# A change to a kernel

A Trainium2 kernel in Tile for eight cores. Each change is traced through the code before it is run; then its result is given, and at the end why.

## The inputs

From the reference program:

~~~python
D_MODEL = 1024
BATCH = 1
SEQ = 1024
DEPTH = 1
HEAD_DIM = 64
MLA_HEADS = 8
MLA_Q_RANK = 256
MLA_KV_RANK = 128
MLA_NOPE_DIM = 64
MLA_ROPE_DIM = 32
MLA_V_DIM = HEAD_DIM
ROPE_THETA = 10000.0
DIL_HEADS = 8
DIL_PAIRS = ((128, 1), (512, 4), (2048, 16))
DIL_BLOCK = 128
DIL_WIDTH = DIL_HEADS * HEAD_DIM
MLA_WIDTH = MLA_HEADS * MLA_V_DIM
MIX_WIDTH = MLA_WIDTH + DIL_WIDTH
IN_SPLITS = (MLA_Q_RANK, MLA_KV_RANK, MLA_ROPE_DIM, DIL_WIDTH, DIL_WIDTH, DIL_WIDTH)
IN_WIDTH = sum(IN_SPLITS)
D_FF = 2816
CONV_WIDTH = 3
Q_BLOCK = 128
DN_ALPHA = (2.0 * DEPTH) ** 0.25
DN_BETA = (8.0 * DEPTH) ** -0.25
LN_EPS = 1e-5
RMS_EPS = 1e-6
kernel_name = "hybrid_mla_dilated_swa_convffn_deepnorm"
_drawn_inputs = setup_float32
def setup_float32(seed: int = 0) -> dict:
    key = jax.random.key(0)
    ks = jax.random.split(key, 17)
    f32 = jnp.float32
    x = jax.random.normal(ks[0], (BATCH, SEQ, D_MODEL), f32)
    col_scale = jnp.concatenate([jnp.ones((IN_WIDTH - DIL_WIDTH,), f32),
                                 jnp.full((DIL_WIDTH,), DN_BETA, f32)])
    w_in = jax.random.normal(ks[1], (D_MODEL, IN_WIDTH), f32) * D_MODEL ** -0.5 * col_scale
    g_cq = 1.0 + 0.02 * jax.random.normal(ks[2], (MLA_Q_RANK,), f32)
    g_ckv = 1.0 + 0.02 * jax.random.normal(ks[3], (MLA_KV_RANK,), f32)
    w_uq = jax.random.normal(ks[4], (MLA_Q_RANK, MLA_HEADS, MLA_NOPE_DIM + MLA_ROPE_DIM), f32) * MLA_Q_RANK ** -0.5
    w_uk = jax.random.normal(ks[5], (MLA_KV_RANK, MLA_HEADS, MLA_NOPE_DIM), f32) * MLA_KV_RANK ** -0.5
    w_uv = jax.random.normal(ks[6], (MLA_KV_RANK, MLA_HEADS, MLA_V_DIM), f32) * MLA_KV_RANK ** -0.5 * DN_BETA
    w_o = jax.random.normal(ks[7], (MIX_WIDTH, D_MODEL), f32) * MIX_WIDTH ** -0.5 * DN_BETA
    ln1_g = 1.0 + 0.02 * jax.random.normal(ks[8], (D_MODEL,), f32)
    ln1_b = 0.02 * jax.random.normal(ks[9], (D_MODEL,), f32)
    w_up = jax.random.normal(ks[10], (D_MODEL, 2 * D_FF), f32) * D_MODEL ** -0.5 * DN_BETA
    conv_w = jax.random.normal(ks[11], (CONV_WIDTH, 2 * D_FF), f32) * CONV_WIDTH ** -0.5
    conv_b = 0.01 * jax.random.normal(ks[12], (2 * D_FF,), f32)
    w_down = jax.random.normal(ks[13], (D_FF, D_MODEL), f32) * D_FF ** -0.5 * DN_BETA
    ln2_g = 1.0 + 0.02 * jax.random.normal(ks[14], (D_MODEL,), f32)
    ln2_b = 0.02 * jax.random.normal(ks[15], (D_MODEL,), f32)
    return {"x": x, "w_in": w_in, "g_cq": g_cq, "g_ckv": g_ckv, "w_uq": w_uq,
            "w_uk": w_uk, "w_uv": w_uv, "w_o": w_o, "ln1_g": ln1_g, "ln1_b": ln1_b,
            "w_up": w_up, "conv_w": conv_w, "conv_b": conv_b, "w_down": w_down,
            "ln2_g": ln2_g, "ln2_b": ln2_b}
def setup_float32(seed=0):
    import zlib
    import numpy as np
    out = dict(_drawn_inputs(seed))
    spreads = {}
    factors = {'g_cq': 8.0,
     'g_ckv': 8.0,
     'ln1_g': 8.418,
     'ln1_b': 8.096,
     'conv_b': 27.479,
     'ln2_g': 23.723,
     'ln2_b': 23.681}
    for name, (base, spread) in spreads.items():
        noise = np.random.default_rng([zlib.crc32(name.encode()), seed]).standard_normal(out[name].shape)
        drawn = base * np.exp(spread * noise) if base else spread * noise
        out[name] = __import__('jax').numpy.asarray(drawn.astype(out[name].dtype))
    for name, factor in factors.items():
        out[name] = (out[name] * factor).astype(out[name].dtype)
    return out
def setup_inputs():
    return {k: jnp.asarray(v).astype(jnp.bfloat16) for k, v in setup_float32(0).items()}
~~~

## The kernel

This version passes the check below. Lines that stand in the diff are not repeated here, as marked.

~~~python
import math
from contextlib import ExitStack
import numpy as np
from concourse import bass, mybir
AX = ("core_a", "core_b", "hbm")
S = 1024
D = 1024
# ... lines 8 to 13 stand in the diff
BF = mybir.dt.bfloat16
F16 = mybir.dt.float16
F32 = mybir.dt.float32
ACT = mybir.ActivationFunctionType
ALU = mybir.AluOpType
AXL = mybir.AxisListType
def input_shard_spec():
    return {
        "w_uq": (None, AX, None),
        "w_uk": (None, AX, None),
        "w_uv": (None, AX, None),
    }
def _tables():
    q = np.arange(128)[:, None]
    k = np.arange(128)[None, :]
    t1 = np.zeros((8, 128, 8, 128), np.float32)
    for dlt in range(8):
        d = 128 * dlt + q - k
        c = ((d >= 0) & (d <= 128)).astype(np.float32)
        c += (d >= 0) & (d % 4 == 0) & (d <= 512)
        c += (d >= 0) & (d % 16 == 0)
        lc = np.where(c > 0, np.log(np.maximum(c, 1.0)), NEG)
        for h in range(8):
            t1[h, :, 7 - dlt, :] = np.where(c > 0, lc - 2.0 ** -(h + 1) * d, NEG)
    t2 = t1[:, :, ::-1, :].transpose(0, 3, 2, 1)
    tri = np.where(q >= k, 0.0, NEG)
    eye = np.eye(128)
    con = np.concatenate([eye, tri, tri.T], 1).astype(np.float16)
    fr = 10000.0 ** (-np.arange(16) / 16.0)
# ... lines 43 to 49 stand in the diff
            sel[p, 2 * (p - 1) + e, e] = 1.0
    return (
        np.ascontiguousarray(t1.reshape(8, 128, 1024)).astype(np.float16),
        np.ascontiguousarray(t2.reshape(8, 128, 1024)).astype(np.float16),
        con,
        cs,
        rp,
        sel,
    )
def kernel(tc, ins, outs):
    nc = tc.nc
    out = outs[0]
    x = ins["x"]
    w_in = ins["w_in"]
    t1n, t2n, conn, csn, rpn, seln = _tables()
    t1d = nc.inline_tensor(t1n, name="t1tab")
    t2d = nc.inline_tensor(t2n, name="t2tab")
    cond = nc.inline_tensor(conn, name="contab")
    csd = nc.inline_tensor(csn, name="cstab")
    rpd = nc.inline_tensor(rpn, name="rptab")
    seld = nc.inline_tensor(seln, name="seltab")
    with ExitStack() as top:
        cp = top.enter_context(tc.sbuf_pool(name="cp", bufs=1))
        wp = top.enter_context(tc.sbuf_pool(name="wp", bufs=1))
        pid = nc.sync.partition_id()
        gpid = nc.gpsimd.partition_id()
        xo = cp.tile([128, D], BF, name="xo")
        nc.sync.dma_start(out=xo[:], in_=x[0, bass.ds(pid * 128, 128), :])
        con = cp.tile([128, 384], F16, name="con")
        nc.scalar.dma_start(out=con[:], in_=cond[:, :])
        ident = con[:, 0:128]
        triS = con[:, 128:256]
        triT = con[:, 256:384]
        identb = cp.tile([128, 128], BF, name="identb")
# ... lines 84 to 89 stand in the diff
            ps = att.enter_context(tc.psum_pool(name="ps", bufs=1))
            def ps_big():
                return ps.tile([128, 1024], F32, name="big", tag="big", bufs=2)
            def ps_st(dt=F32, n=512):
                return ps.tile([128, n], dt, name="st", tag="st", bufs=2)
            def ps_o():
                return ps.tile([128, 512], F32, name="o", tag="o", bufs=1)
# ... lines 97 to 110 stand in the diff
                    out=wd[:, :, s, :],
                    in_=w_in[:, bass.ds(pid * 64 + (416 + 512 * s), 64)].rearrange("(k p) n -> p k n", p=128),
                )
            t1 = ap.tile([128, 1024], F16, name="t1")
# ... lines 115 to 133 stand in the diff
            nc.gpsimd.dma_start(out=wq[:, :, 96:112], in_=uq[:, :, 80:96])
            nc.gpsimd.dma_start(out=wq[:, :, 112:128], in_=uq[:, :, 64:80])
# ... lines 136 to 177 stand in the diff
            junk = ap.tile([128, 256], F32, name="junk")
            ss = ap.tile([128, 2], F32, name="ss")
            nc.scalar.activation(junk[:, 0:256], pc[:, 0:256], ACT.Square, scale=1.0 / 16.0, accum_out=ss[:, 0:1])
            nc.scalar.activation(
                junk[:, 0:128], pc[:, 256:384], ACT.Square, scale=1.0 / math.sqrt(128.0), accum_out=ss[:, 1:2]
            )
            rs = ap.tile([128, 2], F32, name="rs")
            nc.gpsimd.tensor_scalar_add(rs[:], ss[:], 1e-6)
            nc.gpsimd.tensor_tensor(rs[:], rs[:], mh[:], op=ALU.pow)
            cn = ap.tile([128, 512], F16, name="cn")
            nc.gpsimd.memset(cn[:, 384:512], 0.0)
            nc.scalar.mul(cn[:, 0:256], pc[:, 0:256], rs[:, 0:1])
            nc.vector.tensor_scalar_mul(cn[:, 256:384], pc[:, 256:384], rs[:, 1:2])
            krt = ap.tile([128, 4, 16], F32, name="krt")
            x1_, x2_ = pc[:, 384:400], pc[:, 400:416]
            co, si = cs[:, 0:16], cs[:, 16:32]
            nc.vector.tensor_tensor(krt[:, 0, :], x1_, co, op=ALU.mult)
            nc.vector.tensor_tensor(krt[:, 1, :], x2_, si, op=ALU.mult)
            nc.vector.tensor_tensor(krt[:, 2, :], x1_, si, op=ALU.mult)
# ... lines 197 to 203 stand in the diff
            for k in range(3):
# ... lines 205 to 217 stand in the diff
            QM = ap.tile([128, S], F16, name="QM")
            KM = ap.tile([128, S], F16, name="KM")
            VM = ap.tile([128, 8, 65], F16, name="VM")
            nc.gpsimd.memset(QD[64:65, :], 0.0)
            nc.gpsimd.memset(KD[64:65, :], 1.0)
            nc.gpsimd.memset(KM[96:97, :], 1.0)
            nc.gpsimd.memset(VD[:, :, 64:65], 1.0)
            nc.gpsimd.memset(VM[:, :, 64:65], 1.0)
            wqk = wd[:, :, 0:2, :].rearrange("p k s n -> p k (s n)")
            for hf in range(2):
# ... lines 228 to 234 stand in the diff
            pv = ps_o()
            for i in range(8):
# ... lines 237 to 243 stand in the diff
                    )
            nc.scalar.copy(VD[:, :, 0:64], pv[:].rearrange("p (i e) -> p i e", i=8))
            oT = cp.tile([128, 8, 128], F16, name="oT")
            oc = ap.tile([128, 8, 128], F16, name="oc")
            negm = ap.tile([128, 16], F16, name="negm")
            mx = ap.tile([128, 8], F32, name="mx")
            jk = ap.tile([128, 1024], F16, name="jk")
            def phase1(QT, KT, kr, i, dil):
                n = 128 * (i + 1)
                sps = ps_big()
                for c0 in range(0, n, 512):
                    c1 = min(n, c0 + 512)
                    last = c1 == n
                    nc.tensor.matmul(
                        sps[:, c0:c1], QT[0:kr, 128 * i : 128 * i + 128], KT[0:kr, c0:c1],
                        start=True, stop=(dil or not last),
                    )
                if dil:
                    nc.vector.tensor_tensor_reduce(
                        out=jk[:, 0:n], in0=sps[:, 0:n], in1=t1[:, 1024 - n : 1024], scale=1.0, scalar=-60000.0,
                        op0=ALU.add, op1=ALU.max, accum_out=mx[:, i : i + 1],
                    )
                    nm = negm[:, i : i + 1]
                    nc.vector.tensor_scalar_mul(nm, mx[:, i : i + 1], -1.0)
                else:
                    nc.tensor.matmul(sps[:, n - 128 : n], ident, triS, start=False, stop=True)
                    nm = negm[:, 8 + i : 9 + i]
                    nc.vector.tensor_reduce(nm, sps[:, 0:n], axis=AXL.X, op=ALU.max, negate=True)
                pm = ps_m()
                nc.tensor.matmul(pm[:], nm.broadcast_to([128, 128]), ident, start=True, stop=True)
                r = 64 if dil else 96
                nc.scalar.copy(QT[r : r + 1, 128 * i : 128 * i + 128], pm[r : r + 1, :])
            def phase2(QT, KT, V1, kr, hf, dil):
                ops = ps_o()
                ov = ops[:, 0:260].rearrange("p (i e) -> p i e", e=65)
                nj = 4 * hf + 4
                for j in range(nj):
                    q0 = max(512 * hf, 128 * j)
                    n = 512 * hf + 512 - q0
                    stp = ps_st()
                    diag = q0 == 128 * j
                    nc.tensor.matmul(
                        stp[:, 0:n], KT[0:kr, 128 * j : 128 * j + 128], QT[0:kr, q0 : q0 + n],
                        start=True, stop=not (dil or diag),
                    )
                    if dil:
                        d0 = q0 - 128 * j
                        nc.tensor.matmul(stp[:, 0:n], ident, t2[:, d0 : d0 + n], start=False, stop=True)
                    elif diag:
                        nc.tensor.matmul(stp[:, 0:128], ident, triT, start=False, stop=True)
                    p = pt.tile([128, 512], F16, name="p")
                    nc.scalar.activation(p[:, 0:n], stp[:, 0:n], ACT.Exp)
                    for i in range(q0 // 128, 4 * hf + 4):
                        c = 128 * i - q0
                        nc.tensor.matmul(
                            ov[:, i - 4 * hf, :], p[:, c : c + 128], V1[:, j, :], start=(j == 0 and i == 4 * hf), stop=(j == nj - 1)
                        )
                rz = pt.tile([128, 4, 1], F32, name="rz", bufs=2)
                nc.vector.reciprocal(rz[:], ov[:, :, 64:65])
                a = 64 if dil else 0
                nc.vector.tensor_tensor(
                    oc[:, 4 * hf : 4 * hf + 4, a : a + 64], ov[:, :, 0:64], rz[:].broadcast_to([128, 4, 64]), op=ALU.mult
                )
                if not dil:
                    tp = ps_st(F16, 512)
# ... lines 309 to 318 stand in the diff
                for k in range(2):
                    nc.tensor.matmul(
                        pq[:], wq[:, k, :], cg[:, 4 * hf : 4 * hf + 4, 128 * k : 128 * k + 128],
                        start=(k == 0), stop=(k == 1),
                    )
                nc.scalar.mul(QM[0:64, sl], pq[0:64, :], SCALE)
                ra = pt.tile([128, 512], F32, name="ra", bufs=1)
                rb = pt.tile([128, 512], F32, name="rb", bufs=1)
                nc.vector.tensor_tensor(ra[64:96, :], pq[64:96, :], rp[64:96, sl], op=ALU.mult)
                nc.vector.tensor_tensor(rb[64:96, :], pq[96:128, :], rp[96:128, sl], op=ALU.mult)
                nc.vector.tensor_tensor(QM[64:96, sl], ra[64:96, :], rb[64:96, :], op=ALU.add)
                pk = ps_st()
                nc.tensor.matmul(pk[:], wkv[:], cg[:, 4 * hf : 4 * hf + 4, 256:384], start=True, stop=True)
                nc.scalar.copy(KM[0:64, sl], pk[0:64, :])
                nc.gpsimd.tensor_copy(
                    KM[64:96, sl].rearrange("p (r t) -> p r t", r=4), cg[64:96, 4 * hf : 4 * hf + 4, 384:512]
                )
            pv2 = ps_o()
            for i in range(8):
                nc.tensor.matmul(
# ... lines 339 to 355 stand in the diff
            mix = ps_big()
            for n in range(2):
                for k in range(8):
                    nc.tensor.matmul(
                        mix[:, 512 * n : 512 * n + 512], mT[:, k, :], wo[:, k, 512 * n : 512 * n + 512],
                        start=(k == 0), stop=(k == 7),
                    )
            r1 = cp.tile([128, D], F32, name="r1")
            st1 = cp.tile([128, 2, 6], F32, name="st1")
            for n in range(2):
                sl = slice(512 * n, 512 * n + 512)
                nc.vector.scalar_tensor_tensor(
                    r1[:, sl], xo[:, sl], ALPHA, mix[:, sl], op0=ALU.mult, op1=ALU.add
                )
                nc.vector.bn_stats(st1[:, n, :], r1[:, sl])
        with ExitStack() as ffn:
# ... lines 372 to 399 stand in the diff
                )
                cc.wait_inc(recv, inc, acquire=[hg[:]])
            x1T = fp.tile([128, 8, 130], BF, name="x1T")
            for k in range(8):
                pst = ps.tile([128, 128], BF, name="tp", tag="u", bufs=6)
                nc.tensor.transpose(pst[:], xn[:, 128 * k : 128 * k + 128], identb[:])
                gk, bk = par2[:, 3 + k : 4 + k], par2[:, 11 + k : 12 + k]
                if k % 2:
                    nc.scalar.activation(x1T[:, k, 2:130], pst[:], ACT.Identity, scale=gk, bias=bk)
                else:
                    nc.vector.tensor_scalar(x1T[:, k, 2:130], pst[:], gk, bk, op0=ALU.mult, op1=ALU.add)
# ... lines 411 to 443 stand in the diff
                    nc.scalar.activation(
                        y[:, s, :], u[:, s, 2:130], ACT.Identity,
                        scale=par1[:, 2, ct : ct + 1], bias=par1[:, 3, ct : ct + 1],
                    )
                    for t in (1, 0):
                        nc.vector.scalar_tensor_tensor(
                            y[:, s, :], u[:, s, t : t + 128], par1[:, t, ct : ct + 1], y[:, s, :],
                            op0=ALU.mult, op1=ALU.add,
                        )
# ... lines 453 to 483 stand in the diff
            nc.sync.dma_start(out=out[0, :, :].rearrange("(r p) n -> p r n", p=128), in_=ya[:])
~~~

## The check

Each version is built for the chip and then run in the instruction-level simulator with its race detector on. The run must end, and the outputs must be finite and agree with the reference within bounds. A version can fail by a data race, a semaphore race, a deadlock, NaN or inf, wrong values, a read of memory that it has not written, or a refusal by the build. The simulator fills memory that was never written with NaN and refuses most reads of bytes that still belong to an earlier tile. Tile gives a tile its slot at its first write; tiles of one tag take their slots in the order in which the code first writes them, while other ready work may be reordered; a deadlock over slots is found when the kernel is built. The race detector takes semaphore waits and drains, with what follows from them, as order. Queue order serves between TensorE's matmuls and transposes, except in the row-tile case below; on another engine it does not order a compute instruction's write after an earlier compute instruction's read, whatever the distance. It also counts as data races, when nothing orders them, two engines on one PSUM bank and 32-partition quadrant, reads included; two matmuls from different row tiles of one tiling mode into one bank and quadrant; and two Pool instructions in which different Q7 cores both read or both write the same 16 partitions, the cores being counted from each operand's start partition. A wait on an engine's compute instruction covers its earlier compute instructions. Most reads of SBUF or PSUM bytes last written under another tensor's name are refused, padding included.

## Change 1, to the kernel above

~~~diff
--- before.py
+++ after.py
@@ -8,6 +8,8 @@
 DFF = 2816
 NT = 8
 NEG = -30000.0
+EARLY = 7
+LAG = 6
 ALPHA = 2.0 ** 0.25
 SCALE = 1.0 / math.sqrt(96.0)
 G8 = [list(range(8))]
@@ -43,7 +45,7 @@
     ang = np.arange(S)[:, None] * fr[None]
     cs = np.concatenate([np.cos(ang), np.sin(ang)], 1).astype(np.float32)
     cT, sT = np.cos(ang).T * SCALE, np.sin(ang).T * SCALE
-    rp = np.concatenate([cT, cT, -sT, sT], 0).astype(np.float32)
+    rp = np.concatenate([cT, cT, -sT, sT], 0).astype(np.float16)
     sel = np.zeros((8, 16, 2), np.float32)
     for p in range(1, 8):
         for e in range(2):
@@ -84,6 +86,33 @@
         nc.vector.tensor_copy(identb[:], ident)
         mh = cp.tile([128, 2], F32, name="mh")
         nc.gpsimd.memset(mh[:], -0.5)
+        eps = cp.tile([128, 1], F32, name="eps")
+        nc.gpsimd.memset(eps[:], 1e-5)
+        gb = cp.tile([128, 4, D], BF, name="gb")
+        par1 = cp.tile([128, 4, 44], F32, name="par1")
+        par2 = cp.tile([128, 19], F32, name="par2")
+        selb = cp.tile([16, 2], BF, name="selb")
+        bz = cp.tile([128, 8], F32, name="bz")
+        stream = []
+        def wload(dst, src):
+            d = nc.sync.dma_start(out=dst, in_=src)
+            if len(stream) >= 3:
+                tc.add_manual_dep(
+                    d.ins, stream[-3].ins.name,
+                    mybir.DependencyInfo(mybir.DependencyClass.Sync, mybir.DependencyReason.DATA),
+                    reason="bounded weight stream",
+                )
+            stream.append(d)
+        def load_chunk(pool, c):
+            wu = pool.tile([128, 8, 2, 256], BF, name=f"wup{c}")
+            for s in range(2):
+                wload(
+                    wu[:, :, s, :],
+                    ins["w_up"][:, DFF * s + 256 * c : DFF * s + 256 * c + 256].rearrange("(k p) n -> p k n", p=128),
+                )
+            wn = pool.tile([128, 2, D], BF, name=f"wdn{c}")
+            wload(wn[:], ins["w_down"][256 * c : 256 * c + 256, :].rearrange("(k p) n -> p k n", p=128))
+            return wu, wn
         with ExitStack() as att:
             ap = att.enter_context(tc.sbuf_pool(name="ap", bufs=1))
             pt = att.enter_context(tc.sbuf_pool(name="pt", bufs=4))
@@ -97,14 +126,11 @@
             def ps_m(dt=F32, n=128):
                 return ps.tile([128, n], dt, name="m", tag="m", bufs=1)
             wc = ap.tile([128, 8, 416], BF, name="wc")
-            nc.sync.dma_start(out=wc[:], in_=w_in[:, 0:416].rearrange("(k p) n -> p k n", p=128))
-            xr = []
-            for i in range(4):
-                t = pt.tile([128, 2, D], BF, name="xr", bufs=2)
+            for s in range(2):
                 nc.sync.dma_start(
-                    out=t[:], in_=x[0, 256 * i : 256 * i + 256, :].rearrange("(t p) n -> p t n", p=128)
-                )
-                xr.append(t)
+                    out=wc[:, 4 * s : 4 * s + 4, :],
+                    in_=w_in[512 * s : 512 * s + 512, 0:416].rearrange("(k p) n -> p k n", p=128),
+                )
             wd = ap.tile([128, 8, 3, 64], BF, name="wd")
             for s in range(3):
                 nc.sync.dma_start(
@@ -115,19 +141,21 @@
             nc.sync.dma_start(out=t1[:], in_=t1d[bass.ds(pid, 1), :, :].rearrange("o p n -> (o p) n"))
             t2 = ap.tile([128, 1024], F16, name="t2")
             nc.sync.dma_start(out=t2[:], in_=t2d[bass.ds(pid, 1), :, :].rearrange("o p n -> (o p) n"))
+            p2 = ap.tile([19, 128], BF, name="p2")
+            nc.scalar.dma_start(out=p2[0:2, :], in_=ins["g_cq"][:].rearrange("(a p) -> a p", p=128))
+            nc.scalar.dma_start(out=p2[2:3, :], in_=ins["g_ckv"][:].rearrange("(a p) -> a p", p=128))
+            nc.scalar.dma_start(out=p2[3:11, :], in_=ins["ln1_g"][:].rearrange("(a p) -> a p", p=128))
+            nc.scalar.dma_start(out=p2[11:19, :], in_=ins["ln1_b"][:].rearrange("(a p) -> a p", p=128))
             cs = ap.tile([128, 32], F32, name="cs")
-            nc.gpsimd.dma_start(out=cs[:], in_=csd[bass.ds(gpid * 128, 128), :])
-            sel = cp.tile([16, 2], F32, name="sel")
-            nc.gpsimd.dma_start(out=sel[:], in_=seld[bass.ds(gpid, 1), :, :].rearrange("o p n -> (o p) n"))
-            selb = cp.tile([16, 2], BF, name="selb")
-            nc.gpsimd.tensor_copy(selb[:], sel[:])
-            p2 = ap.tile([19, 128], BF, name="p2")
-            nc.gpsimd.dma_start(out=p2[0:2, :], in_=ins["g_cq"][:].rearrange("(a p) -> a p", p=128))
-            nc.gpsimd.dma_start(out=p2[2:3, :], in_=ins["g_ckv"][:].rearrange("(a p) -> a p", p=128))
-            nc.gpsimd.dma_start(out=p2[3:11, :], in_=ins["ln1_g"][:].rearrange("(a p) -> a p", p=128))
-            nc.gpsimd.dma_start(out=p2[11:19, :], in_=ins["ln1_b"][:].rearrange("(a p) -> a p", p=128))
-            rp = ap.tile([128, 1024], F32, name="rp")
-            nc.gpsimd.dma_start(out=rp[64:128, :], in_=rpd[:, :])
+            nc.sync.dma_start(out=cs[:], in_=csd[bass.ds(pid * 128, 128), :])
+            gv = ap.tile([1, 4, D], BF, name="gv")
+            for i, nm in enumerate(("ln1_g", "ln1_b", "ln2_g", "ln2_b")):
+                nc.gpsimd.dma_start(out=gv[:, i, :], in_=ins[nm][:].unsqueeze(0))
+            p1 = ap.tile([44, 4, 128], BF, name="p1")
+            nc.gpsimd.dma_start(
+                out=p1[:, 0:3, :], in_=ins["conv_w"][:, :].rearrange("j (t p) -> t j p", p=128)
+            )
+            nc.gpsimd.dma_start(out=p1[:, 3, :], in_=ins["conv_b"][:].rearrange("(t p) -> t p", p=128))
             wq = ap.tile([128, 2, 128], BF, name="wq")
             uq = ins["w_uq"][:, 0, :].rearrange("(k p) n -> p k n", p=128)
             nc.gpsimd.dma_start(out=wq[:, :, 0:96], in_=uq)
@@ -136,42 +164,46 @@
             wkv = ap.tile([128, 128], BF, name="wkv")
             nc.gpsimd.dma_start(out=wkv[:, 0:64], in_=ins["w_uk"][:, 0, :])
             nc.gpsimd.dma_start(out=wkv[:, 64:128], in_=ins["w_uv"][:, 0, :])
-            p1 = ap.tile([44, 4, 128], BF, name="p1")
-            nc.gpsimd.dma_start(
-                out=p1[:, 0:3, :], in_=ins["conv_w"][:, :].rearrange("j (t p) -> t j p", p=128)
-            )
-            nc.gpsimd.dma_start(out=p1[:, 3, :], in_=ins["conv_b"][:].rearrange("(t p) -> t p", p=128))
+            rp = ap.tile([128, 1024], F16, name="rp")
+            nc.gpsimd.dma_start(out=rp[64:128, :], in_=rpd[:, :])
+            sel = ap.tile([16, 2], F32, name="sel")
+            nc.sync.dma_start(out=sel[:], in_=seld[bass.ds(pid, 1), :, :].rearrange("o p n -> (o p) n"))
+            nc.gpsimd.tensor_copy(selb[:], sel[:])
+            hz = ap.tile([128, 1], F32, name="hz")
+            hzd = nc.inline_tensor(np.array([[0.0]] + [[1.0]] * 7, np.float32), name="hztab")
+            nc.sync.dma_start(out=hz[:], in_=hzd[bass.ds(pid, 1), :].broadcast_to([128, 1]))
             wo = wp.tile([128, 8, D], BF, name="wo", tag="wo")
-            for s in range(2):
-                nc.sync.dma_start(
-                    out=wo[64 * s : 64 * s + 64, :, :],
-                    in_=ins["w_o"][512 * s : 512 * s + 512, :].rearrange("(r p) n -> p r n", p=64),
-                )
-            wup = []
-            for c in range(11):
-                t = wp.tile([128, 8, 2, 256], BF, name=f"wup{c}")
+            for c in range(2):
                 for s in range(2):
-                    nc.sync.dma_start(
-                        out=t[:, :, s, :],
-                        in_=ins["w_up"][:, DFF * s + 256 * c : DFF * s + 256 * c + 256].rearrange(
-                            "(k p) n -> p k n", p=128
-                        ),
-                    )
-                wup.append(t)
-            par2 = cp.tile([128, 19], F32, name="par2")
-            pm = ps_m(BF, 19)
-            nc.tensor.transpose(pm[:, 0:19], p2[:, :], identb[0:19, 0:19])
-            nc.vector.tensor_copy(par2[:], pm[:, 0:19])
+                    wload(
+                        wo[64 * s : 64 * s + 64, 4 * c : 4 * c + 4, :],
+                        ins["w_o"][512 * s + 256 * c : 512 * s + 256 * c + 256, :].rearrange("(r p) n -> p r n", p=64),
+                    )
+            wch = [load_chunk(wp, c) for c in range(EARLY)]
             def transpose_block(src, dst, eng):
                 pst = ps_st(BF, 1024)
                 for k in range(8):
                     nc.tensor.transpose(pst[:, 128 * k : 128 * k + 128], src[:, 128 * k : 128 * k + 128], identb[:])
-                if eng == 0:
-                    nc.vector.tensor_copy(dst, pst[:].rearrange("p (k t) -> p k t", k=8))
-                else:
-                    nc.scalar.copy(dst, pst[:].rearrange("p (k t) -> p k t", k=8))
+                for hh in range(2):
+                    v = pst[:, 512 * hh : 512 * hh + 512].rearrange("p (k t) -> p k t", k=4)
+                    if hh == 0:
+                        nc.vector.tensor_copy(dst[:, 0:4, :], v)
+                    else:
+                        nc.scalar.copy(dst[:, 4:8, :], v)
             xoT = ap.tile([128, 8, 128], BF, name="xoT")
-            transpose_block(xo[:, :], xoT[:], 0)
+            transpose_block(xo[:, :], xoT, 0)
+            xT = [ap.tile([128, 8, 4, 128], BF, name=f"xT{i}") for i in range(2)]
+            with tc.collective(
+                replica_groups=G8, shared_outs=[xT[0][:], xT[1][:]], sems=2, stream="x"
+            ) as cc:
+                incs = [
+                    cc.remote_dma_broadcast_einops(
+                        xT[i][:], xoT[:, 4 * i : 4 * i + 4, :], remote_sem=cc.sems[i], repeat="R p k t -> S p R k t"
+                    )
+                    for i in range(2)
+                ]
+                for i in range(2):
+                    cc.wait_inc(cc.sems[i], incs[i], acquire=[xT[i][:]])
             pc = ps_o()
             for k in range(8):
                 nc.tensor.matmul(pc[:, 0:416], xoT[:, k, :], wc[:, k, :], start=(k == 0), stop=(k == 7))
@@ -197,7 +229,15 @@
             nc.vector.tensor_tensor(krt[:, 3, :], x2_, co, op=ALU.mult)
             nc.vector.tensor_tensor(cn[:, 448:464], krt[:, 0, :], krt[:, 1, :], op=ALU.subtract)
             nc.vector.tensor_tensor(cn[:, 464:480], krt[:, 2, :], krt[:, 3, :], op=ALU.add)
-            pct = ps_o().bitcast(F16) if False else ps.tile([128, 512], F16, name="pct", tag="o", bufs=1)
+            pm = ps_m(BF, 19)
+            nc.tensor.transpose(pm[:, 0:19], p2[:, :], identb[0:19, 0:19])
+            nc.vector.tensor_copy(par2[:], pm[:, 0:19])
+            nc.vector.tensor_scalar_mul(bz[:], par2[:, 11:19], hz[:])
+            for j in range(4):
+                pm = ps_m(BF, 44)
+                nc.tensor.transpose(pm[:, 0:44], p1[:, j, :], identb[0:44, 0:44])
+                nc.vector.tensor_copy(par1[:, j, :], pm[:, 0:44])
+            pct = ps.tile([128, 512], F16, name="pct", tag="o", bufs=1)
             for k in range(4):
                 nc.tensor.transpose(pct[:, 128 * k : 128 * k + 128], cn[:, 128 * k : 128 * k + 128], ident)
             cT = ap.tile([128, 512], F16, name="cT")
@@ -205,13 +245,22 @@
                 nc.scalar.mul(cT[:, 128 * k : 128 * k + 128], pct[:, 128 * k : 128 * k + 128], par2[:, k : k + 1])
             nc.vector.tensor_copy(cT[:, 384:512], pct[:, 384:512])
             cg = ap.tile([128, 8, 512], F16, name="cg")
-            with tc.collective(replica_groups=G8, shared_outs=[cg[:]], sems=1) as cc:
+            with tc.collective(replica_groups=G8, shared_outs=[cg[:]], sems=1, stream="c") as cc:
                 (recv,) = cc.sems
                 inc = cc.remote_dma_broadcast_einops(cg[:], cT[:], remote_sem=recv, repeat="R p f -> S p R f")
                 cc.wait_inc(recv, inc, acquire=[cg[:]])
-            xT = ap.tile([128, 8, S], BF, name="xT")
-            for i in range(8):
-                transpose_block(xr[i // 2][:, i % 2, :], xT[:, :, 128 * i : 128 * i + 128], i % 2)
+            one = ap.tile([1, 128], BF, name="one")
+            nc.gpsimd.memset(one[:], 1.0)
+            for i in range(4):
+                pg = ps_big()
+                for n in range(2):
+                    nc.tensor.matmul(
+                        pg[:, 512 * n : 512 * n + 512], one[:], gv[:, i, 512 * n : 512 * n + 512], start=True, stop=True
+                    )
+                if i % 2:
+                    nc.vector.tensor_copy(gb[:, i, :], pg[:])
+                else:
+                    nc.scalar.copy(gb[:, i, :], pg[:])
             QD = ap.tile([128, S], F16, name="QD")
             KD = ap.tile([128, S], F16, name="KD")
             VD = ap.tile([128, 8, 65], F16, name="VD")
@@ -228,7 +277,7 @@
                 pq = ps_st()
                 for k in range(8):
                     nc.tensor.matmul(
-                        pq[:], wqk[:, k, :], xT[:, k, 512 * hf : 512 * hf + 512], start=(k == 0), stop=(k == 7)
+                        pq[:], wqk[:, k, :], xT[k // 4][:, 4 * hf : 4 * hf + 4, k % 4, :], start=(k == 0), stop=(k == 7)
                     )
                 nc.scalar.mul(QD[0:64, 512 * hf : 512 * hf + 512], pq[0:64, :], 0.125)
                 nc.vector.tensor_copy(KD[0:64, 512 * hf : 512 * hf + 512], pq[64:128, :])
@@ -237,7 +286,7 @@
                 for k in range(8):
                     nc.tensor.matmul(
                         pv[:, 64 * i : 64 * i + 64],
-                        xT[:, k, 128 * i : 128 * i + 128],
+                        xT[k // 4][:, i, k % 4, :],
                         wd[:, k, 2, :],
                         start=(k == 0),
                         stop=(k == 7),
@@ -309,10 +358,9 @@
                     for i in range(4):
                         nc.tensor.transpose(tp[:, 128 * i : 128 * i + 128], oc[:, 4 * hf + i, :], ident)
                     nc.vector.tensor_copy(oT[:, 4 * hf : 4 * hf + 4, :], tp[:].rearrange("p (i t) -> p i t", i=4))
-            for hf in range(2):
-                for i in range(4 * hf, 4 * hf + 4):
-                    phase1(QD, KD, 65, i, True)
-                phase2(QD, KD, VD, 65, hf, True)
+            for i in range(8):
+                phase1(QD, KD, 65, i, True)
+            phase2(QD, KD, VD, 65, 0, True)
             for hf in range(2):
                 sl = slice(512 * hf, 512 * hf + 512)
                 pq = ps_st()
@@ -339,17 +387,16 @@
                     pv2[:, 64 * i : 64 * i + 64], cg[:, i, 256:384], wkv[:, 64:128], start=True, stop=True
                 )
             nc.scalar.copy(VM[:, :, 0:64], pv2[:].rearrange("p (i e) -> p i e", i=8))
-            for hf in range(2):
-                for i in range(4 * hf, 4 * hf + 4):
-                    phase1(QM, KM, 96, i, False)
-                phase2(QM, KM, VM, 97, hf, False)
-            par1 = cp.tile([128, 4, 44], F32, name="par1")
-            for j in range(4):
-                pm = ps_m(BF, 44)
-                nc.tensor.transpose(pm[:, 0:44], p1[:, j, :], identb[0:44, 0:44])
-                nc.vector.tensor_copy(par1[:, j, :], pm[:, 0:44])
+            for i in range(4):
+                phase1(QM, KM, 96, i, False)
+            phase2(QD, KD, VD, 65, 1, True)
+            for i in range(4, 8):
+                phase1(QM, KM, 96, i, False)
+            phase2(QM, KM, VM, 97, 0, False)
+            phase2(QM, KM, VM, 97, 1, False)
+            nc.scalar.preload_act_table(ACT.Sqrt)
             mT = cp.tile([128, 8, 128], F16, name="mT")
-            with tc.collective(replica_groups=G8, shared_outs=[mT[:]], sems=1) as cc:
+            with tc.collective(replica_groups=G8, shared_outs=[mT[:]], sems=1, stream="o") as cc:
                 (recv,) = cc.sems
                 inc = cc.remote_dma_broadcast_einops(mT[:], oT[:], remote_sem=recv, rearrange="R p S f -> S p R f")
                 cc.wait_inc(recv, inc, acquire=[mT[:]])
@@ -372,28 +419,17 @@
             fp = ffn.enter_context(tc.sbuf_pool(name="fp", bufs=1, reuse_waits="tile"))
             fw = ffn.enter_context(tc.sbuf_pool(name="fw", bufs=3, reuse_waits="tile"))
             ps = ffn.enter_context(tc.psum_pool(name="ps2", bufs=1, reuse_waits="tile"))
-            wdn = fp.tile([128, 22, D], BF, name="wdn")
-            for c in range(0, 22, 4):
-                e = min(22, c + 4)
-                nc.sync.dma_start(
-                    out=wdn[:, c:e, :],
-                    in_=ins["w_down"][128 * c : 128 * e, :].rearrange("(k p) n -> p k n", p=128),
-                )
-            gb = {}
-            for nm in ("ln1_g", "ln1_b", "ln2_g", "ln2_b"):
-                t = fp.tile([128, D], BF, name=nm)
-                nc.gpsimd.dma_start(out=t[:], in_=ins[nm][:].unsqueeze(0).broadcast_to([128, D]))
-                gb[nm] = t
+            wch += [load_chunk(fp, c) for c in range(EARLY, 11)]
             mv = cp.tile([128, 2], F32, name="mv")
             rstd = cp.tile([128, 1], F32, name="rstd")
             nc.vector.bn_aggr(mv[:], st1[:].rearrange("p a b -> p (a b)"))
-            nc.gpsimd.tensor_scalar_add(rstd[:], mv[:, 1:2], 1e-5)
-            nc.gpsimd.tensor_tensor(rstd[:], rstd[:], mh[:, 0:1], op=ALU.pow)
+            nc.scalar.activation(rstd[:], mv[:, 1:2], ACT.Sqrt, bias=eps[:])
+            nc.vector.reciprocal(rstd[:], rstd[:])
+            nc.scalar.preload_act_table(ACT.Gelu_apprx_tanh)
             xn = fp.tile([128, D], BF, name="xn")
             nc.vector.tensor_scalar(xn[:], r1[:], mv[:, 0:1], rstd[:], op0=ALU.subtract, op1=ALU.mult)
-            hl = fp.tile([2, D], BF, name="hl")
             hg = fp.tile([16, D], BF, name="hg")
-            with tc.collective(replica_groups=G8, shared_outs=[hg[:]], sems=1) as cc:
+            with tc.collective(replica_groups=G8, shared_outs=[hg[:]], sems=1, stream="h") as cc:
                 (recv,) = cc.sems
                 inc = cc.remote_dma_broadcast_einops(
                     hg[:], xn[126:128, :], remote_sem=recv, repeat="R p f -> S (R p) f"
@@ -411,33 +447,27 @@
             ph = ps.tile([128, 8, 2], F32, name="ph", tag="u", bufs=6)
             for k in range(8):
                 nc.tensor.matmul(ph[:, k, :], hg[:, 128 * k : 128 * k + 128], selb[:], start=True, stop=True)
-            hz = fp.tile([128, 1], F32, name="hz")
-            nc.gpsimd.dma_start(out=hz[:], in_=nc.inline_tensor(
-                np.array([[0.0]] + [[1.0]] * 7, np.float32), name="hztab")[bass.ds(gpid, 1), :].broadcast_to([128, 1]))
-            bz = fp.tile([128, 8], F32, name="bz")
-            nc.vector.tensor_scalar_mul(bz[:], par2[:, 11:19], hz[:])
             for e in range(2):
                 hm = fp.tile([128, 8], F32, name=f"hm{e}")
                 nc.vector.tensor_tensor(hm[:], ph[:, :, e], par2[:, 3:11], op=ALU.mult)
                 nc.vector.tensor_tensor(x1T[:, :, e], hm[:], bz[:], op=ALU.add)
             x1a = fp.tile([128, D], F32, name="x1a")
-            nc.gpsimd.tensor_tensor(x1a[:], xn[:], gb["ln1_g"][:], op=ALU.mult)
-            nc.gpsimd.tensor_tensor(x1a[:], x1a[:], gb["ln1_b"][:], op=ALU.add)
-            acc = ps.tile([128, D], F32, name="acc")
+            nc.gpsimd.tensor_tensor(x1a[:], xn[:], gb[:, 0, :], op=ALU.mult)
+            nc.gpsimd.tensor_tensor(x1a[:], x1a[:], gb[:, 1, :], op=ALU.add)
+            acc = [ps.tile([128, 512], F32, name=f"acc{n}") for n in range(2)]
             h = fp.tile([128, 22, 128], BF, name="h")
-            def down(j):
-                for n in range(2):
-                    nc.tensor.matmul(
-                        acc[:, 512 * n : 512 * n + 512], h[:, j, :], wdn[:, j, 512 * n : 512 * n + 512],
-                        start=(j == 0), stop=(j == 21),
-                    )
+            def down(j, n):
+                nc.tensor.matmul(
+                    acc[n][:], h[:, j, :], wch[j // 2][1][:, j % 2, 512 * n : 512 * n + 512],
+                    start=(j == 0), stop=(j == 21),
+                )
             for j in range(22):
                 u = ps.tile([128, 2, 130], F32, name="u", tag="u", bufs=6)
                 y = fw.tile([128, 2, 128], F32, name="y")
                 for s in range(2):
                     for k in range(8):
                         nc.tensor.matmul(
-                            u[:, s, :], wup[j // 2][:, k, s, 128 * (j % 2) : 128 * (j % 2) + 128], x1T[:, k, :],
+                            u[:, s, :], wch[j // 2][0][:, k, s, 128 * (j % 2) : 128 * (j % 2) + 128], x1T[:, k, :],
                             start=(k == 0), stop=(k == 7),
                         )
                     ct = 22 * s + j
@@ -453,31 +483,34 @@
                 gl = fw.tile([128, 128], F32, name="gl")
                 nc.scalar.activation(gl[:], y[:, 1, :], ACT.Gelu_apprx_tanh)
                 nc.gpsimd.tensor_tensor(h[:, j, :], gl[:], y[:, 0, :], op=ALU.mult)
-                if j >= 3:
-                    down(j - 3)
-            for j in range(19, 22):
-                down(j)
+                if j >= LAG:
+                    down(j - LAG, 0)
+                    down(j - LAG, 1)
+            nc.scalar.preload_act_table(ACT.Sqrt)
+            for n in range(2):
+                for j in range(22 - LAG, 22):
+                    down(j, n)
             r2 = r1
             st2 = fp.tile([128, 2, 6], F32, name="st2")
             for n in range(2):
                 sl = slice(512 * n, 512 * n + 512)
                 nc.vector.scalar_tensor_tensor(
-                    r2[:, sl], x1a[:, sl], ALPHA, acc[:, sl], op0=ALU.mult, op1=ALU.add
+                    r2[:, sl], x1a[:, sl], ALPHA, acc[n][:], op0=ALU.mult, op1=ALU.add
                 )
                 nc.vector.bn_stats(st2[:, n, :], r2[:, sl])
             mv2 = fp.tile([128, 2], F32, name="mv2")
             rstd2 = fp.tile([128, 1], F32, name="rstd2")
             nc.vector.bn_aggr(mv2[:], st2[:].rearrange("p a b -> p (a b)"))
-            nc.gpsimd.tensor_scalar_add(rstd2[:], mv2[:, 1:2], 1e-5)
-            nc.gpsimd.tensor_tensor(rstd2[:], rstd2[:], mh[:, 0:1], op=ALU.pow)
+            nc.scalar.activation(rstd2[:], mv2[:, 1:2], ACT.Sqrt, bias=eps[:])
+            nc.vector.reciprocal(rstd2[:], rstd2[:])
             yo = fp.tile([128, D], BF, name="yo")
             for n in range(2):
                 sl = slice(512 * n, 512 * n + 512)
                 nc.vector.tensor_scalar(r2[:, sl], r2[:, sl], mv2[:, 0:1], rstd2[:], op0=ALU.subtract, op1=ALU.mult)
-                nc.vector.tensor_tensor(r2[:, sl], r2[:, sl], gb["ln2_g"][:, sl], op=ALU.mult)
-                nc.vector.tensor_tensor(yo[:, sl], r2[:, sl], gb["ln2_b"][:, sl], op=ALU.add)
+                nc.vector.tensor_tensor(r2[:, sl], r2[:, sl], gb[:, 2, sl], op=ALU.mult)
+                nc.vector.tensor_tensor(yo[:, sl], r2[:, sl], gb[:, 3, sl], op=ALU.add)
             ya = wp.tile([128, 8, D], BF, name="ya", tag="wo")
-            with tc.collective(replica_groups=G8, shared_outs=[ya[:]], sems=1) as cc:
+            with tc.collective(replica_groups=G8, shared_outs=[ya[:]], sems=1, stream="y") as cc:
                 (recv,) = cc.sems
                 inc = cc.remote_dma_broadcast_einops(ya[:], yo[:], remote_sem=recv, repeat="R p f -> S p R f")
                 cc.wait_inc(recv, inc, acquire=[ya[:]])
~~~

### Trace

1. The diff, hunk by hunk:
- Constants `EARLY = 7`, `LAG = 6`; table `rp` becomes float16.
- `eps`, `gb`, `par1`, `par2`, `selb`, `bz` go into `cp`; `wload` adds manual dependencies, `load_chunk` pairs up/down weights.
- `wc` comes in two DMAs; `xr` goes; `p2` moves to the scalar queue, `cs`, `sel`, `hz` to sync; `gv` is new.
- `wo` comes in four pieces; seven chunks load early; `transpose_block` splits its evacuation over two engines; collective "x" fills `xT[0..1]`.
- The `par2`, `bz`, `par1` transposes (tag "m") sit before `pct`; `gb` is built by matmul in tag "big".
- Q/K/V matmuls index the new `xT`; the attention phases are reordered; Sqrt/Gelu table preloads appear.
- FFN: four late chunks, Sqrt plus reciprocal, `acc` in two tiles, lag 6, new tail order; collectives get stream names.

2. Does SBUF still fit? `wp`: `wo` 16384 plus 7 x (8192 + 4096) = 102400 bytes. `cp`: about 20300 (`gb` 8192, `r1` 4096, `xo`, `oT`, `mT` 2048 each). `ap`: about 71000, with `xT` 16384, `gv` 8192, `cg` 8192, `wc` 6656. `pt`: about 8300. That gives about 202000 against about 208 KiB = 212992, a margin of about 11000. In the FFN, `fp` has 4 x 12288 plus about 18000, so about 67000, and `fw` 4608; the sum with `wp` and `cp` is about 194000. Both fit.

3. PSUM: attention has big 2 x 2 banks, st 2, o 1, m 1 = 8. `pst` as BF [128,1024] is 2048 bytes, one bank. The FFN has "u" 6 and `acc0`, `acc1` one each = 8. No growth.

4. In `transpose_block`, `nc.vector.tensor_copy(dst[:, 0:4, :], v)` and `nc.scalar.copy(dst[:, 4:8, :], v)` read halves of one bank. Do two readers collide? As the Trainium skill's PSUM page has it, two engines reading one bank and quadrant is a collision. Both views belong to the one tile `pst`, though, and Tile serialises same-bank pairs of different engines within a tensor, so a wait comes between them. The outputs are disjoint halves of `xoT`.

5. The "x" collective: the source `xoT[:, 4i:4i+4, :]` is [128,4,128], the destination `xT[i]` is [128,8,4,128], pattern `"R p k t -> S p R k t"`. Element [p,R,k,t] is token 128R+t, feature 128(4i+k)+p. For k=0: `xT[0][:, 4hf:4hf+4, 0, :]`; k=5: `xT[1][..., 1, :]`; k=7: `xT[1][..., 3, :]`. Each gives 4 x 128 = 512 columns in token order. V uses `[:, i, k % 4, :]`, [128,128]. Contraction matches `wd[:, k]`. Each half has its own semaphore and `acquire=[xT[i][:]]`, so a wait cannot be met by the other half's increments. Both are declared in `shared_outs`. The internals of streams are not printed; every core runs the same order of collectives.

6. Weight chain: the first three loads have no edge; the fourth waits on the first; the last is number 4 + 33 = 37, waiting on number 34. Every edge points to an earlier sync DMA. The late chunks need `att` bytes; those release when attention reads end, and no attention operand is loaded after them on the sync queue (`sel`, `hz`, `wo`, early chunks all precede). No cycle appears there.

7. Weight layout: `wo` piece (s,c) takes rows 512s+256c+64r+p into slot 4c+r, the old mapping. `wdn` chunk c, k holds rows 128(2c+k)+p; `wch[j // 2][1][:, j % 2, ...]` reads j=0 from chunk 0, j=13 from chunk 6 slot 1, j=21 from chunk 10 slot 1. `wch` has 7+4 = 11 entries.

8. Who writes the moved names first? `par2` is copied from `pm` before the `cT` scaling and before `bz`; `hz` is loaded earlier; `par1` gets all four rows from `p1`. `selb` is copied from `sel`, whose DMA is traced before it. `eps` is memset. `gv` rows 0..3 are each loaded before the K=1 matmul with `one`, memset to 1.0; bf16 products with 1 are exact, and `gb[:, i, :]` is filled whole. Rows 0..3 are ln1_g, ln1_b, ln2_g, ln2_b, matching later uses.

9. Tag order with one slot: "o" is written as pc, pct, pv, ops, pv2, ops, ops, ops. `pct` waits on readers of `pc` (`junk`, `cn`, `krt`), which need `cs`, `mh` and no later "o" tile. `cT` needs `par2`, transposed before `pct`. "m" is par2, par1 x 4, then phase1; each is evacuated by the next vector or scalar instruction. "big" is four `pg`, sixteen `sps`, `mix`, two slots. No tile waits on a later one of its tag.

10. Reordered attention: `phase1(QD, ...)` for i writes QD row 64, columns 128i; its own matmul reads those columns while they hold the memset 0.0. All eight run before `phase2(QD, ..., 0)`. MLA i=0..3, then QD half 1, then i=4..7, then QM halves 0 and 1. The transposes of `oc[:, 4hf+i, :]` need columns 64:128 from QD phase2 of the same half: both come earlier. Columns of `negm` are distinct between the two kinds; repeated writes to `jk` are tracked by Tile. Every `oc` byte is written before it is read.

11. Removed Pool work: the `rstd` operations no longer stand between the KM copies and `x1a`. The KM copy starts at partition 64, so Q7 cores 0 and 1 handle 64:96, where `x1a` uses cores 4 and 5. Is that ordered? `x1a` waits for `xn` on Vector, which follows `mix`, which follows phase2 reading KM after its wait on that copy. The chain orders them. The new memsets `eps` and `one` start at partition 0, so each core keeps its own partitions; `selb` likewise.

12. Normalisation: `nc.scalar.activation(rstd[:], mv[:, 1:2], ACT.Sqrt, bias=eps[:])` gives sqrt(var+1e-5); reciprocal on Vector finishes it. The skill recommends not using Rsqrt directly, and this form avoids it; the fit error is tiny beside bf16. `rp` in float16 feeds a Vector multiply with PSUM as the other input, legal, with rounding near 2^-11. The builder call `preload_act_table` is not defined in the printed lines; it changes no operand.

13. Down projection: j=6 issues down(0,0), down(0,1); j=21 issues down(15, ...); the tail runs 16..21 for n=0, then n=1. Each `acc[n]` gets start at 0 and stop at 21, 22 contributions in order. Separate tiles are separate banks, so Vector reading `acc[0]` while TensorE fills `acc[1]` does not collide.

14. Weighing: no printed line yields a fault. The riskiest access is the paired read of `pst` in one bank, closed by Tile's same-tensor bank ordering; next is the two-semaphore "x" collective, closed by `acquire=[xT[i][:]]` on its own semaphore. Residual doubt rests on unprinted builder behaviour for streams and manual edges. The forecast is a pass.

Verdict before the run: it passes the check (chance of passing: 79 in 100).

### Result

The version passed the check.

## Why change 1 passed

A near version read memory that it had not written, or went out of bounds:

~~~text
concourse.bass_interp.WorkerFailure: Worker process crashed during simulation: 1 (exit code 1), 2 (exit code 1), 4 (exit code 1), 6 (exit code 1), 8 (exit code 1)
Worker 1 raised RuntimeError: Attempt to read data for sbuf tensor par2_116 (id: 13) accessed memory that's uninitialized
(The other workers' errors are in this exception's `raised`, and on stderr.)
~~~

From that version to this one:

~~~diff
--- before.py
+++ after.py
@@ -230,5 +230,13 @@
             nc.vector.tensor_tensor(cn[:, 448:464], krt[:, 0, :], krt[:, 1, :], op=ALU.subtract)
             nc.vector.tensor_tensor(cn[:, 464:480], krt[:, 2, :], krt[:, 3, :], op=ALU.add)
-            pct = ps_o().bitcast(F16) if False else ps.tile([128, 512], F16, name="pct", tag="o", bufs=1)
+            pm = ps_m(BF, 19)
+            nc.tensor.transpose(pm[:, 0:19], p2[:, :], identb[0:19, 0:19])
+            nc.vector.tensor_copy(par2[:], pm[:, 0:19])
+            nc.vector.tensor_scalar_mul(bz[:], par2[:, 11:19], hz[:])
+            for j in range(4):
+                pm = ps_m(BF, 44)
+                nc.tensor.transpose(pm[:, 0:44], p1[:, j, :], identb[0:44, 0:44])
+                nc.vector.tensor_copy(par1[:, j, :], pm[:, 0:44])
+            pct = ps.tile([128, 512], F16, name="pct", tag="o", bufs=1)
             for k in range(4):
                 nc.tensor.transpose(pct[:, 128 * k : 128 * k + 128], cn[:, 128 * k : 128 * k + 128], ident)
@@ -242,12 +250,4 @@
                 inc = cc.remote_dma_broadcast_einops(cg[:], cT[:], remote_sem=recv, repeat="R p f -> S p R f")
                 cc.wait_inc(recv, inc, acquire=[cg[:]])
-            pm = ps_m(BF, 19)
-            nc.tensor.transpose(pm[:, 0:19], p2[:, :], identb[0:19, 0:19])
-            nc.vector.tensor_copy(par2[:], pm[:, 0:19])
-            nc.vector.tensor_scalar_mul(bz[:], par2[:, 11:19], hz[:])
-            for j in range(4):
-                pm = ps_m(BF, 44)
-                nc.tensor.transpose(pm[:, 0:44], p1[:, j, :], identb[0:44, 0:44])
-                nc.vector.tensor_copy(par1[:, j, :], pm[:, 0:44])
             one = ap.tile([1, 128], BF, name="one")
             nc.gpsimd.memset(one[:], 1.0)
~~~

The riskiest move is the new home of `par2`. It feeds `nc.scalar.mul(cT[:, 128 * k : 128 * k + 128], ..., par2[:, k : k + 1])` and later the `x1T` scale and bias. In this version `nc.vector.tensor_copy(par2[:], pm[:, 0:19])` stands before `pct` and therefore before that loop, so the tracked write precedes the first read in program order and Tile makes the read wait for it.

The near version had the same transpose and copy after the "c" collective, below the `cT` loop. A read traced before any write has no writer to wait for, so the scale operand held unwritten bytes. The message says so: `Attempt to read data for sbuf tensor par2_116 ... uninitialized`. The message names the tensor, not the reading instruction; the `cT` multiply is the only read of `par2` above the old place of the copy.

The deciding rule comes from the check as stated and from the message: a version can fail by a read of memory that it has not written. Dependencies follow the order in which the code is traced. `par1` and `bz` moved along with it; their printed readers come in the FFN, after either place.

On a chip. No chip run of this version is shown, and a pass in the simulator leaves that open.

The trace in hindsight. The forecast was right. Step 8 decided it: "`par2` is copied from `pm` before the `cT` scaling and before `bz`". Step 9 adds that the `par2` transpose precedes `pct`.

Step 11 holds: the cores are counted from the operand's start partition, so the KM copy, which starts at partition 64, has cores 0 and 1 on 64:96, while `x1a` starts at partition 0 and has cores 4 and 5 there. The ordering chain that the step gives keeps the two apart.

Step 12 rested on the unprinted `preload_act_table`, and step 5 on unprinted stream internals; the pass settles both for the simulator. The manual-edge and slot-cycle doubt of step 6 is settled too: the kernel builds and ends.

To carry over. When a change moves the load or copy that fills a small parameter tile, list every reader of that tile in code order and check that the write is traced above the first one, including scale operands inside short loops.
